# A change to a kernel

A Trainium2 kernel in raw Bass. Each change is traced through the code before it is run; then its result is given, and at the end why.

## The inputs

From the reference program:

~~~python
D_MODEL = 1024
BATCH = 1
SEQ = 256
DEPTH = 2
CHUNK = 64
N_MIXERS = 2
N_SSM_LAYERS = (DEPTH + N_MIXERS - 1) // N_MIXERS
N_ATTN_LAYERS = DEPTH // N_MIXERS
SSM_GROUP = 16
SSM_GROUPS = D_MODEL // SSM_GROUP
SSM_STATE = 64
DT_MIN = 1e-3
DT_MAX = 1e-1
DIFF_HEAD_DIM = 64
DIFF_HEADS = D_MODEL // (2 * DIFF_HEAD_DIM)
V_HEAD_DIM = 2 * DIFF_HEAD_DIM
ROPE_THETA = 10000.0
Q_BLOCK = 128
N_EXPERT_GROUPS = 4
EXPERTS_PER_GROUP = 8
TOP_K = 2
D_EXPERT = D_MODEL // 4
EPS = 1e-6
kernel_name = "hybrid_s5_diffattn_hiermoe_stream"
_drawn_inputs = setup_inputs
def setup_inputs(seed: int = 0) -> dict:
    key = jax.random.key(seed)
    ks = jax.random.split(key, 32)
    f32 = jnp.float32
    def nrm(k, shape, scale):
        return jax.random.normal(k, shape, f32) * scale
    NA, NB, L = N_SSM_LAYERS, N_ATTN_LAYERS, DEPTH
    G, P, HG = SSM_GROUPS, SSM_STATE, SSM_GROUP
    NG, NE, F = N_EXPERT_GROUPS, EXPERTS_PER_GROUP, D_EXPERT
    D = D_MODEL
    n_idx = jnp.arange(P, dtype=f32)
    return {
        'x': nrm(ks[0], (BATCH, SEQ, D), 1.0),
        'norm_mix_g': 1.0 + nrm(ks[1], (L, D), 0.02),
        'norm_ffn_g': 1.0 + nrm(ks[2], (L, D), 0.02),
        'final_norm_g': 1.0 + nrm(ks[3], (D,), 0.02),
        'ssm_w_in': nrm(ks[4], (NA, D, D), D ** -0.5),
        'ssm_lam_re': -0.5 + nrm(ks[5], (NA, G, P), 0.01),
        'ssm_lam_im': math.pi * n_idx + nrm(ks[6], (NA, G, P), 0.01),
        'ssm_log_dt': jax.random.uniform(ks[7], (NA, G), f32, math.log(DT_MIN), math.log(DT_MAX)),
        'ssm_b_re': nrm(ks[8], (NA, G, P, HG), (0.5 / HG) ** 0.5),
        'ssm_b_im': nrm(ks[9], (NA, G, P, HG), (0.5 / HG) ** 0.5),
        'ssm_c_re': nrm(ks[10], (NA, G, HG, P), (0.5 / P) ** 0.5),
        'ssm_c_im': nrm(ks[11], (NA, G, HG, P), (0.5 / P) ** 0.5),
        'ssm_d': nrm(ks[12], (NA, D), 1.0),
        'ssm_w_glu': nrm(ks[13], (NA, D, 2 * D), D ** -0.5),
        'attn_w_qkv': nrm(ks[14], (NB, D, 3 * D), D ** -0.5),
        'attn_lambda_q1': nrm(ks[15], (NB, DIFF_HEAD_DIM), 0.1),
        'attn_lambda_k1': nrm(ks[16], (NB, DIFF_HEAD_DIM), 0.1),
        'attn_lambda_q2': nrm(ks[17], (NB, DIFF_HEAD_DIM), 0.1),
        'attn_lambda_k2': nrm(ks[18], (NB, DIFF_HEAD_DIM), 0.1),
        'attn_subln_g': 1.0 + nrm(ks[19], (NB, V_HEAD_DIM), 0.02),
        'attn_w_o': nrm(ks[20], (NB, D, D), D ** -0.5),
        'moe_w_router_group': nrm(ks[21], (L, D, NG), D ** -0.5),
        'moe_b_router_group': nrm(ks[22], (L, NG), 0.01),
        'moe_w_router_expert': nrm(ks[23], (L, D, NG, NE), D ** -0.5),
        'moe_b_router_expert': nrm(ks[24], (L, NG, NE), 0.01),
        'moe_w_gate': nrm(ks[25], (L, NG, NE, D, F), D ** -0.5),
        'moe_w_up': nrm(ks[26], (L, NG, NE, D, F), D ** -0.5),
        'moe_w_down': nrm(ks[27], (L, NG, NE, F, D), F ** -0.5),
    }
def setup_inputs(seed=0):
    import zlib
    import numpy as np
    out = dict(_drawn_inputs(seed))
    spreads = {}
    factors = {'final_norm_g': 3.013, 'ssm_lam_re': 8.0, 'attn_subln_g': 3.108}
    for name, (base, spread) in spreads.items():
        noise = np.random.default_rng([zlib.crc32(name.encode()), seed]).standard_normal(out[name].shape)
        drawn = base * np.exp(spread * noise) if base else spread * noise
        out[name] = __import__('jax').numpy.asarray(drawn.astype(out[name].dtype))
    for name, factor in factors.items():
        out[name] = (out[name] * factor).astype(out[name].dtype)
    return out
~~~

## The kernel

This version passes the check below. Parts that the changes do not touch are left out, as marked.

~~~python
import math
from contextlib import ExitStack
import numpy as np
import concourse.bass as bass
from concourse import mybir
F32 = mybir.dt.float32
I32 = mybir.dt.int32
BF16 = mybir.dt.bfloat16
ALU = mybir.AluOpType
ACT = mybir.ActivationFunctionType
AX = mybir.AxisListType
P = 128
D = 1024
T = 256
TT = T // P
KD = D // P
EPS = 1e-6
SB = 4
M = T // SB
PAIRS = 32
PC = 32
OCT = 8
H = 8
DH = 64
CHUNK = 64
NG, NE, FE = 4, 8, 256
E = NG * NE
QE = 4
NQ = E // QE
SLOTS = 32
MAXPASS = T // SLOTS
UNIT = 4096
UNITS = 6
NO = -1.0e30
C_ID = 0
C_BEFORE = C_ID + P
C_ONES = C_BEFORE + P
C_SLOT = C_ONES + P
C_SKIP = C_SLOT + T + SLOTS
C_ROPE = C_SKIP + PC
C_STEP = C_ROPE + TT * 4 * 32
C_UPTO = C_STEP + NQ * 7
C_TURN = C_UPTO + 9 * 8
C_N = C_TURN + 1
def constants():
# ... lines 46 to 56 left out
    for tt in range(TT):
        c[:, C_ROPE + 128 * tt:C_ROPE + 128 * (tt + 1)] = rope[tt]
    c[:, C_STEP:C_STEP + NQ * 7] = np.tile(SLOTS * np.arange(1, 8), NQ)
# ... lines 60 to 62 left out
def spread(ap, axis, n):
    a = ap.unsqueeze(axis)
    shape = list(a.shape)
    shape[axis] = n
    return a.to_broadcast(shape)
def build(nc, a, out):
    with ExitStack() as ctx:
        ctx.enter_context(nc.allow_non_contiguous_dma(reason="short runs of the small parameters"))
        def sb(name, shape, dt=F32):
            return ctx.enter_context(nc.sbuf_tensor(name, shape, dt))
        def sem(name):
            return ctx.enter_context(nc.semaphore(name))
        ring = sb("ring", [P, UNITS, UNIT])
# ... lines 76 to 84 left out
        work = sb("work", [P, 18560])
        ps = ctx.enter_context(nc.psum_tensor("ps", [P, 8, 512], F32))
        ident = con[:, C_ID:C_ID + P]
        before = con[:, C_BEFORE:C_BEFORE + P]
        ones = con[:, C_ONES:C_ONES + P]
        def part(off, n):
            return work[:, off:off + n]
        Fw = part(0, 4096).rearrange("p (r c) -> p r c", r=PAIRS)
        W2 = part(4096, 8192).rearrange("p (i r c) -> p i r c", i=2, r=PAIRS)
        X = part(12288, 64 * M).rearrange("p (o i r m) -> p o i r m", o=PAIRS // OCT, i=2, r=OCT)
# ... lines 95 to 126 left out
        lam2 = work[0:32, 12352:13376].rearrange("p (n c) -> p n c", c=P)
        t3 = xr[:, 0, 0:4, :].rearrange("p k q -> p (k q)")
        t4 = xr[:, 0, 4:8, :].rearrange("p k q -> p (k q)")
        decay = ([pre[:, 6144 + 512 * n:6656 + 512 * n] for n in range(2)] +
                 [xr[:, 1, 4 * n:4 * n + 4, :].rearrange("p k q -> p (k q)") for n in range(2)])
        rot1, rot2 = pre[:, 4096:5120], pre[:, 11264:12288]
        sig = part(12288, 1024).rearrange("p (n c) -> p n c", n=2)
        o = 0
        xg = part(o, 1024).rearrange("p (k s) -> p k s", k=KD)
        o += 1024
        sel = part(o, 128).bitcast(BF16).rearrange("p (a s) -> p a s", a=TT)
        o += 128
        scw = part(o, 256).rearrange("p (a s) -> p a s", a=TT)
# ... lines 140 to 184 left out
        atT = gains[:, 0, :].rearrange("p (b n) -> p b n", b=2)
        groups = [(0, 0, 4, 4, 6, 7, 0), (0, 4, 4, 4, 6, 7, 0),
                  (1, 0, 2, 0, 4, 6, 0), (1, 2, 2, 2, 4, 6, 256), (1, 4, 2, 0, 4, 7, 0), (1, 6, 2, 2, 4, 7, 256)]
        exps = [8, 16, 20, 24, 28, 32]
        s_con, s_x, s_lam, s_bc, s_router, s_gain0, s_gain, s_att, s_wo = (
            sem(n) for n in ("con_in", "x_in", "lam_in", "bc_in", "router_in", "gain0_in", "gain_in", "att_in", "wo_in"))
        landed = [sem(f"landed{u}") for u in range(UNITS)]
        used = [sem(f"used{u}") for u in range(UNITS)]
        out_done = sem("out_done")
        dstep, pstep = sem("dve_steps"), sem("pool_steps")
        squares, var_ready, root_ready, normed = (sem(n) for n in ("squares", "var_ready", "root_ready", "normed"))
        hT_psum, hT_ready = sem("hT_psum"), sem("hT_ready")
        mixed = sem("mixed")
# ... lines 198 to 201 left out
        w1_ready, w2_ready, w1_turned, w1T_ready = (sem(n) for n in ("w1_ready", "w2_ready", "w1_turned", "w1T_ready"))
# ... lines 203 to 207 left out
        y_done, g_ready = sem("y_done"), sem("g_ready")
        glu_done, sig_ready, glu_prod = sem("glu_done"), sem("sig_ready"), sem("glu_prod")
        logits_turned, logits_kept = sem("logits_turned"), sem("logits_kept")
        logits_done, gate_sub, gate_exp, mask_ready, pos_done, cum_ready = (
            sem(n) for n in ("logits_done", "gate_sub", "gate_exp", "mask_ready", "pos_done", "cum_ready"))
# ... lines 213 to 215 left out
        gu_done, sil_ready, hid_ready, hid_turned, down_done, y_ready, scattered, x_added = (
            sem(n) for n in ("gu_done", "sil_ready", "hid_ready", "hid_turned", "down_done",
                             "y_ready", "scattered", "x_added"))
        qkv_done, qkv_kept, v_kept, qk_turned, qkT_ready = (
            sem(n) for n in ("qkv_done", "qkv_kept", "v_kept", "qk_turned", "qkT_ready"))
        lam_sum, lam_exp = sem("lam_sum"), sem("lam_exp")
        scores_done, peak_ready, exp_ready, att_ready, att_turned, attT_ready, av_done = (
            sem(n) for n in ("scores_done", "peak_ready", "exp_ready", "att_ready", "att_turned", "attT_ready", "av_done"))
        osq, ovar, oroot, o_ready, o_turned, oT_ready, wo_done = (
            sem(n) for n in ("osq", "ovar", "oroot", "o_ready", "o_turned", "oT_ready", "wo_done"))
        final_ready = sem("final_ready")
        win = [ring[:, u, :].rearrange("p (k n) -> p k n", k=KD) for u in range(UNITS)]
        gu = [ring[:, u, :].rearrange("p (e g k f) -> p e g k f", e=QE, g=2, k=2) for u in range(4)]
        dn = [ring[:, 4 + u, :].rearrange("p (e n) -> p e n", e=QE) for u in range(2)]
        def qround(l, q):
            return l * (NQ + 1) + 1 + q
        MOST = 2 * MAXPASS * NQ
        def passes_of(eng, l, q):
            return (eng.value_load(cum[l][0:1, bass.ds(q + NQ, 1)], min_val=0, max_val=MOST),
                    eng.value_load(cum[l][0:1, bass.ds(q, 1)], min_val=1, max_val=MAXPASS))
        def passes_through(eng, l):
            return eng.value_load(cum[l][0:1, 2 * NQ:2 * NQ + 1], min_val=0, max_val=MOST)
        def stack(copy, half, n):
            quad, j = n // 4, n % 4
            ups = ps[:, 2 * half:2 * half + 2, :].rearrange("p b n -> p (b n)").rearrange("p (c m s) -> p c m s", c=KD // 2, s=SB)
            dst = U4[32 * j:32 * j + 32, :, :].rearrange("p (c a) m -> p c a m", a=4)[:, 4 * half:4 * half + 4, quad, :]
            return copy(dst, ups[32 * quad:32 * quad + 32, :, :, SB - 1 - j])
        def table_of(o):
            pr = slice(OCT * o, OCT * o + OCT)
            high = lambda i: spread(turns8[:, i, :, pr].rearrange("p n r -> p r n"), 3, 8)
            low = lambda i: spread(turns[:, i, 0:8, pr].rearrange("p n r -> p r n"), 2, 8)
            place = lambda i: table[:, i, pr, :].rearrange("p r (h l) -> p r h l", h=8)
            return high, low, place
        block = ctx.enter_context(nc.Block())
        @block.sync
        def _(sp):
            sp.dma_start(x[:], a["x"].rearrange("b (a p) d -> p (b a) d", p=P)).then_inc(s_x, 16)
            sp.dma_start(con[:], a["con"]).then_inc(s_con, 16)
            def columns(u, w, c0, kp):
                src = w.rearrange("(p k) n -> p k n" if kp else "(k p) n -> p k n", k=KD)
                for half in range(2):
                    sp.dma_start(win[u][:, 4 * half:4 * half + 4, :],
                                 src[:, 4 * half:4 * half + 4, c0:c0 + 512]).then_inc(landed[u], 16)
            sp.dma_start(gains[:, 0, :], a["norm_mix_g"][0].partition_broadcast(P)).then_inc(s_gain0, 16)
            columns(0, a["ssm_w_in"][0], 0, True)
# ... lines 261 to 263 left out
            columns(1, a["ssm_w_in"][0], 512, True)
            for l in range(2):
                sp.dma_start(wr[:, l, :, 0:NG], a["moe_w_router_group"][l].rearrange("(p k) n -> p k n", k=KD)).then_inc(s_router, 16)
                sp.dma_start(wr[:, l, :, NG:], a["moe_w_router_expert"][l].rearrange("(p k) g e -> p k (g e)", k=KD)).then_inc(s_router, 16)
                sp.dma_start(rb[:, l, 0:NG], a["moe_b_router_group"][l].partition_broadcast(P)).then_inc(s_router, 16)
                sp.dma_start(rb[:, l, NG:], a["moe_b_router_expert"][l].rearrange("g e -> (g e)").partition_broadcast(P)).then_inc(s_router, 16)
            sp.wait_ge(v_done, 8)
            sp.wait_ge(w1T_ready, 16)
            sp.wait_ge(k_done, 4)
            columns(3, a["ssm_w_glu"][0], 512, False)
            sp.wait_ge(state, 3)
            sp.wait_ge(last_state, 1)
            for u in (2, 4, 5):
                columns(u, a["ssm_w_glu"][0], 512 * (u - 2), False)
            def quartet(l, q):
                def experts(name):
                    w = a[name][l].rearrange("g e r c -> (g e) (r c)")
                    return w[bass.ds(q * QE, QE), :]
                base = l + 1 + before_q
                for u in range(4):
                    sp.wait_ge(used[u], base)
                    for g, name in enumerate(("moe_w_gate", "moe_w_up")):
                        src = experts(name).rearrange("e (p n) -> p e n", p=P)[:, :, 512 * u:512 * u + 512]
                        sp.dma_start(gu[u][:, :, g, :, :].rearrange("p e k f -> p e (k f)"), src).then_inc(landed[u], 16)
                for u in range(2):
                    sp.wait_ge(used[4 + u], base)
                    src = experts("moe_w_down").rearrange("e (k p n) -> p k e n", k=2, p=P)
                    for half in range(2):
                        sp.dma_start(dn[u][:, 2 * half:2 * half + 2, :],
                                     src[:, u, 2 * half:2 * half + 2, :]).then_inc(landed[4 + u], 16)
            for l in range(2):
                before_q = 0 if l == 0 else total
                quartet(l, 0)
                if l == 0:
                    sp.wait_ge(g_ready, 64)
                    sp.wait_ge(mixed, 4)
                    sp.dma_start(wo, a["attn_w_o"][0].rearrange("(k p) n -> p k n", p=P)).then_inc(s_wo, 16)
                sp.wait_ge(cum_ready, l + 1)
                with sp.Fori(1, NQ) as q:
                    before_q, _ = passes_of(sp, l, q)
                    quartet(l, q)
                total = passes_through(sp, l)
                if l == 0:
                    for u in range(UNITS):
                        sp.wait_ge(used[u], total + 1)
                        columns(u, a["attn_w_qkv"][0], 512 * u, True)
            for tt in range(TT):
                sp.wait_ge(final_ready, tt + 1)
                sp.dma_start(out[0, tt * P:(tt + 1) * P, :], xr[:, tt, :, :].rearrange("p k q -> p (k q)")).then_inc(out_done, 16)
            sp.wait_ge(out_done, 32)
        @block.gpsimd
        def _(pool):
            def gain(i, src):
                pool.dma_start(gains[:, i % 2, :], src.partition_broadcast(P)).then_inc(s_gain, 16)
            def pool_link(ins, n):
                ins.then_inc(pstep, 1)
                pool.wait_ge(pstep, n)
# ... lines 321 to 332 left out
            for o in range(PAIRS // OCT):
# ... lines 334 to 336 left out
                for i in range(2):
                    pool.tensor_tensor(v4(t3), pw(0 if i == 0 else 2), cc(0), ALU.mult).then_inc(pstep, 1)
                    pool_link(pool.tensor_tensor(v4(t4), pw(1 if i == 0 else 0), cc(1), ALU.mult), n + 2)
                    for g in range(2):
# ... lines 341 to 359 left out
            for o in range(3):
# ... lines 361 to 370 left out
                pool.sem_inc(state, 1)
            pool.wait_ge(y_done, PAIRS)
            gain(1, a["norm_ffn_g"][0])
            def split(l):
                for i in range(2):
                    pool.wait_ge(part_ready, 3 * l + i + 1)
                    pool.tensor_tensor(xr[:], xr[:], parts[i], ALU.subtract).then_inc(rest_ready, 1)
            split(0)
            for i, g in ((2, a["norm_mix_g"][1]), (3, a["norm_ffn_g"][1]), (4, a["final_norm_g"])):
                pool.wait_ge(s_gain, 16 * (i - 1))
                pool.wait_ge(normed, 2 * (i - 1))
                if i == 4:
                    pool.wait_ge(mixed, 8)
                gain(i, g)
            split(1)
            pool.wait_ge(s_gain, 64)
        @block.scalar
        def _(act):
            def dma(dst, src, s):
                act.dma_start(dst, src).then_inc(s, 16)
            dma(lam[:, 0, :], a["ssm_lam_re"][0].rearrange("(r g) p -> r (g p)", g=2), s_lam)
            dma(lam[:, 1, :], a["ssm_lam_im"][0].rearrange("(r g) p -> r (g p)", g=2), s_lam)
            dma(small[0:32, 0:2], a["ssm_log_dt"][0].rearrange("(r g) -> r g", g=2), s_lam)
            dma(drep[0:8, :], a["ssm_d"][0].rearrange("(c p) -> c p", p=P), s_lam)
            def norm(i):
                for tt in range(TT):
                    act.activation(xr[:, tt, :, :].rearrange("p k q -> p (k q)"), x[:, tt, :], ACT.Square,
                                   accum_out=small[:, 8 + tt:9 + tt]).then_inc(squares, 1)
                act.wait_ge(var_ready, i + 1)
                act.activation(small[:, 12:14], small[:, 10:12], ACT.Sqrt).then_inc(root_ready, 1)
                if i < 4:
                    act.wait_ge(hT_psum, i + 1)
                    for b in range(4):
                        act.copy(hT[:, 2 * b:2 * b + 2, :].rearrange("p k t -> p (k t)"), ps[:, b, :]).then_inc(hT_ready, 1)
# ... lines 405 to 420 left out
            def first(o):
                for i in range(2):
                    for g in range(2):
                        h = slice(64 * g, 64 * g + 64)
                        act.copy(W1[h, i, :, 0, 16 * g:16 * g + 16], Bb[h, i, OCT * o:OCT * o + OCT, :]).then_inc(w1_first, 1)
            def own(half):
                act.wait_ge(k_ready, half + 1)
                for j in range(SB):
                    for r in range(4):
                        kps = ps[32 * r:32 * r + 32, 6 + half, :].rearrange("p (q n) -> p q n", q=KD // 2)
                        dst = Fw[32 * j:32 * j + 32, 16 * half:16 * half + 16, :].rearrange("p (q a) n -> p q a n", a=4)
                        act.copy(dst[:, :, r, 32 * (3 - j):P], kps[:, :, 0:32 * (j + 1)]).then_inc(f_ready, 1)
            act.wait_ge(u_done, 4)
            act.wait_ge(normed, 2)
# ... lines 435 to 455 left out
            for b in range(4):
                act.wait_ge(y_done, 8 * b + 8)
                for n in range(16):
                    quad, s = n // 4, n % 4
                    src = ps[32 * s:32 * s + 32, b, :].rearrange("p (c a m) -> p c a m", c=2, a=4)[:, :, quad, :]
                    dst = gT[32 * quad:32 * quad + 32, 2 * b:2 * b + 2, :].rearrange("p c (m s) -> p c m s", s=SB)[:, :, :, s]
                    act.activation(dst, src, ACT.Gelu_apprx_tanh).then_inc(g_ready, 1)
            for n in range(4):
                act.wait_ge(glu_done, n + 1)
                if n >= 1:
                    act.wait_ge(mixed, n)
                act.activation(sig[:, 0, :], ps[:, 5 + 2 * (n % 2), :], ACT.Sigmoid).then_inc(sig_ready, 1)
            def moe(l):
                act.wait_ge(logits_turned, l + 1)
                act.copy(lgT[0:NG + E, :], ps[0:NG + E, 4, 0:T]).then_inc(logits_kept, 1)
                act.copy(parts[0], xr[:]).then_inc(part_ready, 1)
                act.wait_ge(gate_sub, 2 * l + 1)
                act.activation(rt[:, 8:16], rt[:, 8:16], ACT.Exp).then_inc(gate_exp, 1)
                act.wait_ge(gate_sub, 2 * l + 2)
                act.activation(rt[:, 128:144], rt[:, 128:144], ACT.Exp).then_inc(gate_exp, 1)
                for i in range(2):
                    act.wait_ge(rest_ready, 2 * l + i + 1)
                    act.copy(parts[i + 1], xr[:]).then_inc(part_ready, 1)
                act.wait_ge(cum_ready, l + 1)
                with act.Fori(0, NQ) as q:
                    n0, passes = passes_of(act, l, q)
                    with act.Fori(0, passes) as p:
                        n = n0 + p
                        act.wait_ge(sw_turned, n + 1)
                        act.copy(kept[:, bass.ds(p, 1), 256:512].rearrange("p n c -> p (n c)"), ps[:, 3, 0:256]).then_inc(sw_ready, 1)
                        act.wait_ge(gathered, 2 * n + 2)
                        act.copy(xg[:, 4:8, :].rearrange("p k s -> p (k s)"), ps[:, 1, :]).then_inc(xg_ready, 1)
                        act.wait_ge(gu_done, n + 1)
                        act.activation(sil, ps[:, 2, 0:256], ACT.Silu).then_inc(sil_ready, 1)
                    with act.Fori(0, passes) as p:
                        n = n0 + p
                        act.wait_ge(sw_ready, n + 1)
                        act.wait_ge(scattered, 2 * n + 1)
                        act.copy(swT, kept[:, bass.ds(p, 1), 256:512].rearrange("p n c -> p (n c)")).then_inc(back_ready, 1)
                        act.wait_ge(down_done, n + 2)
                        act.copy(yy[:, 0:512], ps[:, 4, :]).then_inc(y_ready, 1)
                total = passes_through(act, l)
                act.wait_ge(x_added, 2 * total + 2)
# ... lines 499 to 507 left out
            def keep_v(tt):
                for c in range(4, 6):
                    act.wait_ge(qkv_done, 6 * tt + c + 1)
                    act.copy(vv[:, tt, 512 * c - 2048:512 * c - 1536], ps[:, c if tt == 0 else c % 2, :]).then_inc(v_kept, 1)
            def keep_qk(tt, c):
                act.wait_ge(qk_turned, 4 * tt + c + 1)
                act.copy(qk[:, 4 * c:4 * c + 4, tt * P:(tt + 1) * P],
                         ps[:, (6 if tt == 0 else 2) + c % 2, :].rearrange("p (h t) -> p h t", h=4)).then_inc(qkT_ready, 1)
# ... lines 516 to 528 left out
            def keep_att(g):
                act.wait_ge(att_turned, g + 1)
                if g >= 2:
                    act.wait_ge(av_done, g - 1)
                act.copy(atT[:, g % 2, :], ps[:, groups[g][4], :]).then_inc(attT_ready, 1)
            def keep_o(n):
                act.wait_ge(av_done, (1, 2, 4, 6)[n])
                act.copy(osb[n // 2][:, 512 * (n % 2):512 * (n % 2) + 512], ps[:, (7, 7, 6, 7)[n], :]).then_inc(osq, 1)
            def root_o(b):
                act.wait_ge(ovar, b + 1)
                act.activation(asm[:, 32 + 8 * b:40 + 8 * b], asm[:, 16 + 8 * b:24 + 8 * b], ACT.Sqrt).then_inc(oroot, 1)
            def keep_oT(b, c, bank):
                act.wait_ge(o_turned, 2 * b + c + 1)
                act.copy(oT[:, 4 * c:4 * c + 4, b * P:(b + 1) * P],
                         ps[:, bank, :].rearrange("p (h t) -> p h t", h=4)).then_inc(oT_ready, 1)
# ... lines 544 to 577 left out
        def _(dve):
            count = [0]
            def link(ins):
                count[0] += 1
                ins.then_inc(dstep, 1)
                dve.wait_ge(dstep, count[0])
# ... lines 584 to 603 left out
            L = lambda n: lam[:, n, :]
            V = lambda n: lam2[:, n, :]
# ... lines 606 to 610 left out
            MAGIC = 1.5 * 2.0 ** 23
# ... lines 612 to 619 left out
            PI_IN = 3.1415925
# ... lines 621 to 644 left out
            TP = ps[:, 6, 0:192].rearrange("p (n r) -> p n r", n=6)
# ... lines 646 to 658 left out
            def cmul(dst, n, v, w):
                s = [t1[:, 128 * k:128 * k + 32 * n].rearrange("p (n r) -> p n r", n=n) for k in range(4)]
                TTo(s[0], v(0), w(0), ALU.mult)
                TTo(s[1], v(1), w(1), ALU.mult)
                TTo(s[2], v(0), w(1), ALU.mult)
                link(TTo(s[3], v(1), w(0), ALU.mult))
                TTo(dst(0), s[0], s[1], ALU.subtract)
                link(TTo(dst(1), s[2], s[3], ALU.add))
            def powers(table, lo, n, by, base):
                cmul(lambda i: table[:, i, lo:lo + n, :], n,
                     lambda i: table[:, i, base:base + n, :], lambda i: spread(table[:, i, by, :], 1, n))
            def to_one(table, n):
                s = [t[:, 0:32 * n].rearrange("p (n r) -> p n r", n=n) for t in (t1, t2)]
                v = [table[:, i, 1:n + 1, :] for i in range(2)]
                TTo(s[0], v[0], v[0], ALU.mult)
                link(TTo(s[1], v[1], v[1], ALU.mult))
                link(TTo(s[0], s[0], s[1], ALU.add))
                link(TS(s[0], s[0], -0.5, 1.5, ALU.mult, ALU.add))
                TTo(v[0], v[0], s[0], ALU.mult)
                link(TTo(v[1], v[1], s[0], ALU.mult))
# ... lines 679 to 729 left out
            def tabulate(o):
                high, low, place = table_of(o)
                for i, op in enumerate((ALU.subtract, ALU.add)):
                    TTo(v8(t1), high(0), low(i), ALU.mult)
                    link(TTo(v8(t2), high(1), low(1 - i), ALU.mult))
                    link(TTo(place(i), v8(t1), v8(t2), op))
                dve.sem_inc(table_ready, 1)
# ... lines 737 to 770 left out
            def skips(half):
                dve.wait_ge(k_done, 2 * half + 2)
                taps = ps[:, 6 + half, :].rearrange("p (q n) -> p q n", q=KD // 2)[:, :, 0:PC]
                TTo(taps, taps, skip[:, 4 * half:4 * half + 4, :], ALU.add).then_inc(k_ready, 1)
# ... lines 775 to 788 left out
            def first_best(dst, v, n, best, tmp, least):
                link(RED(best, v, AX.X, ALU.max))
                link(TTo(tmp, v, spread(best, 2, n), ALU.is_equal))
                link(STT(tmp, tmp, -16.0, spread(con[:, C_SLOT:C_SLOT + n], 1, TT), ALU.mult, ALU.add))
                link(RED(least, tmp, AX.X, ALU.min))
                link(TTo(dst, tmp, spread(least, 2, n), ALU.is_equal))
            def moe(l):
# ... lines 796 to 861 left out
                def choose(q, p, builds):
                    for tt in range(TT):
                        TTo(sel4(sel)[:, tt], spread(slot1[:, tt, strip(q)], 2, SLOTS),
                            spread(con[:, slots(p)], 1, QE), ALU.is_equal).then_inc(sel_built, 1)
                    dve.wait_ge(sel_built, 2 * builds)
                    for tt in range(TT):
                        TTo(sel4(scw)[:, tt], sel4(sel)[:, tt],
                            spread(comb[:, tt, strip(q)], 2, SLOTS), ALU.mult).then_inc(sel_ready, 1)
# ... lines 870 to 872 left out
                with dve.Fori(0, NQ) as q:
                    n0, passes = passes_of(dve, l, q)
                    built = n0 + q + (NQ + 1) * l
                    with dve.Fori(0, passes) as p:
# ... lines 877 to 883 left out
                        dve.wait_ge(hid_turned, n + 1)
                        dve.tensor_copy(kept[:, bass.ds(p, 1), 0:256].rearrange("p n c -> p (n c)"), ps[:, 3, 256:512]).then_inc(hidT_kept, 1)
                    dve.wait_ge(hidT_kept, n0 + 2)
                    dve.wait_ge(down_done, n0 + 1)
                    dve.tensor_copy(hidT, kept[:, 0, 0:256]).then_inc(down_ready, 1)
                    dve.wait_ge(sel_ready, 2 * (built + passes) + 3)
                    choose(q + 1, 0, built + passes + 2)
                    with dve.Fori(0, passes) as p:
                        n = n0 + p
                        dve.wait_ge(down_done, n + 2)
                        dve.tensor_copy(yy[:, 512:1024], ps[:, 5, :]).then_inc(y_ready, 1)
                        dve.tensor_copy(hidT, kept[:, bass.ds(p + 1, 1), 0:256].rearrange("p n c -> p (n c)")).then_inc(down_ready, 1)
                        for tt in range(TT):
                            dve.wait_ge(scattered, 2 * n + 2 + tt)
# ... lines 898 to 911 left out
            def rotate(tt, c):
                cs = con[:, C_ROPE + 128 * tt:C_ROPE + 128 * tt + 64]
                sn = con[:, C_ROPE + 128 * tt + 64:C_ROPE + 128 * tt + 128]
                i = 4 * tt + c
                dve.wait_ge(qkv_done, 6 * tt + c + 1)
                if i:
                    dve.wait_ge(qkv_kept, i)
# ... lines 919 to 921 left out
                ra, rc = (v.rearrange("p (h n) -> p h n", h=8) for v in (rope1, rope2))
                TTo(ra, src, spread(cs, 1, 8), ALU.mult).then_inc(dstep, 1)
                TTo(rc[:, :, 0:32], src[:, :, 32:64], spread(sn[:, 0:32], 1, 8), ALU.mult).then_inc(dstep, 1)
                count[0] += 2
                link(TTo(rc[:, :, 32:64], src[:, :, 0:32], spread(sn[:, 32:64], 1, 8), ALU.mult))
                TTo(nat[:, c % 2, :], rope1, rope2, ALU.add).then_inc(qkv_kept, 1)
            def peak(g):
                b, _, heads, sbank, _, _, _ = groups[g]
                keys = P * (b + 1)
                row = soft_row[:, g % 2, :]
                dve.wait_ge(scores_done, g + 1)
                sv = ps[:, sbank:sbank + 2, :].rearrange("p j (h n) -> p j h n", h=heads)
                for j in range(2):
                    ins = dve.memset(sv[0:CHUNK, j, :, keys - CHUNK:keys], NO)
                link(ins)
                link(RED(row[:, 0:2 * heads].rearrange("p (j h) -> p j h", j=2), sv, AX.X, ALU.max))
                TS(row[:, 8:8 + 2 * heads], row[:, 0:2 * heads], -(DH ** -0.5), None, ALU.mult).then_inc(peak_ready, 1)
# ... lines 939 to 955 left out
            def norm_o(b):
                hv = osb[b].rearrange("p (h e) -> p h e", h=H)
                sqv = osq2.rearrange("p (h e) -> p h e", h=H)
                dve.wait_ge(osq, 2 * b + 2)
                dve.wait_ge(qkv_kept, 8)
                link(TTo(sqv, hv, hv, ALU.mult))
                link(RED(asm[:, 16 + 8 * b:24 + 8 * b], sqv, AX.X, ALU.add))
                TS(asm[:, 16 + 8 * b:24 + 8 * b], asm[:, 16 + 8 * b:24 + 8 * b], 1.0 / P, EPS, ALU.mult, ALU.add).then_inc(ovar, 1)
                dve.wait_ge(oroot, b + 1)
                link(dve.reciprocal(asm[:, 32 + 8 * b:40 + 8 * b], asm[:, 32 + 8 * b:40 + 8 * b]))
                link(TTo(hv, hv, spread(asm[:, 32 + 8 * b:40 + 8 * b], 2, P), ALU.mult))
                TTo(hv, hv, spread(subg, 1, H), ALU.mult).then_inc(o_ready, 1)
            def add_mix(n, bank):
                b, c = n // 2, n % 2
                dve.wait_ge(wo_done, n + 1)
                TTo(x[:, b, 512 * c:512 * c + 512], x[:, b, 512 * c:512 * c + 512], ps[:, bank, :], ALU.add).then_inc(mixed, 1)
            for c in range(4):
                rotate(0, c)
# ... lines 974 to 999 left out
        def _(pe):
            mm = pe.matmul
            def turn(i):
                pe.wait_ge(normed, 2 * i + 2)
                for k in range(KD):
                    for tt in range(TT):
                        ins = pe.transpose(ps[:, k // 2, 256 * (k % 2) + P * tt:256 * (k % 2) + P * tt + P], xr[:, tt, k, :], ident)
                ins.then_inc(hT_psum, 1)
# ... lines 1008 to 1011 left out
            for c in range(KD):
                if c % 4 == 0:
                    pe.wait_ge(landed[c // 4], 32)
                if c == 0:
                    pe.wait_ge(hT_ready, 4)
# ... lines 1017 to 1037 left out
            def taps(o):
                pe.wait_ge(w2_ready, o + 1)
                for r in range(OCT):
                    pair = OCT * o + r
                    q = slice(32 * (pair % 4), 32 * (pair % 4) + 32)
                    at0 = P * (pair // 4 % 4)
                    for lo, hi, tap in ((0, PC, Cb), (PC, P, W2)):
                        for i in range(2):
                            ins = mm(ps[q, 6 + pair // 16, at0 + lo:at0 + hi], W1[:, i, r, 0, :], tap[:, i, pair, 0:hi - lo],
                                     start=(i == 0), stop=(i == 1))
                ins.then_inc(k_done, 1)
            for o in range(PAIRS // OCT):
                pe.wait_ge(w1_first, 4 * o + 4)
                if o == 0:
                    pe.wait_ge(w1_ready, 1)
                taps(o)
                pe.wait_ge(w1_ready, o + 1)
                if o == 0:
                    pe.wait_ge(u4_ready, 32)
                else:
                    pe.wait_ge(w1T_ready, 4 * o)
                for i in range(2):
                    for r in range(OCT):
# ... lines 1061 to 1073 left out
            def y(pair):
                return ps[:, pair // 8, 64 * (pair % 8):64 * (pair % 8) + 64]
            for o in range(4):
                pe.wait_ge(f_ready, 16 if o < 2 else 32)
                for r in range(OCT * o, OCT * o + OCT):
                    mm(y(r), Fw[:, r, :], U4[:, r, :], start=(r % 8 == 0), stop=False, skip_group_check=True)
# ... lines 1080 to 1083 left out
                for r in range(OCT):
                    for i in range(2):
                        ins = mm(y(OCT * o + r), W2[:, i, OCT * o + r, :], X[:, o, i, r, :], start=False, stop=(i == 1),
                                 skip_group_check=True)
                    ins.then_inc(y_done, 1)
            for n in range(4):
                tt, c = n // 2, n % 2
                if n >= 2:
                    pe.wait_ge(mixed, n - 1)
                for half in range(2):
                    u = 2 + 2 * half + c
                    pe.wait_ge(landed[u], 32)
                    for k in range(KD):
                        if n == 0 and half == 0 and k % 2 == 0:
                            pe.wait_ge(g_ready, 8 * k + 16)
                        ins = mm(ps[:, 4 + 2 * (n % 2) + half, :], gT[:, k, tt * P:(tt + 1) * P], win[u][:, k, :],
                                 start=(k == 0), stop=(k == KD - 1))
                    if n >= 2:
                        if half == 0:
                            ins.then_inc(used[u], 1)
                ins.then_inc(glu_done, 1)
                if n == 3:
# ... lines 1106 to 1108 left out
            def moe(l):
# ... lines 1110 to 1120 left out
                mm(ps[:, 5, 160:192], before, msk[:, 1, :], start=True, stop=False)
                mm(ps[:, 5, 160:192], ones, msk[:, 0, :], start=False, stop=True)
                mm(ps[:, 5, 192:224], ones, msk[:, 0, :], start=True, stop=False)
                mm(ps[:, 5, 192:224], ones, msk[:, 1, :], start=False, stop=True).then_inc(pos_done, 1)
                pe.wait_ge(cum_ready, l + 1)
                pe.wait_ge(part_ready, 3 * l + 3)
                with pe.Fori(0, NQ) as q:
                    n0, passes = passes_of(pe, l, q)
                    rounds = (q + (qround(l, 0) + 1)) * 32
                    with pe.Fori(0, passes) as p:
                        n = n0 + p
                        pe.wait_ge(sel_ready, 2 * (n + q) + (2 * (NQ + 1) * l + 3))
                        pe.wait_ge(hidT_kept, n + 1)
                        for tt in range(TT):
                            ins = pe.transpose(ps[:, 3, P * tt:P * tt + P], scw[:, tt, :], ident)
                        ins.then_inc(sw_turned, 1)
# ... lines 1137 to 1145 left out
                        for k in range(KD):
                            if k % 2 == 0:
                                pe.wait_ge(landed[k // 2], rounds)
                            for e in range(QE):
                                s = slice(32 * e, 32 * e + 32)
                                ins = mm(ps[s, 2, :], xg[:, k, s], gu[k // 2][:, e, :, k % 2, :],
                                         start=(k == 0), stop=(k == KD - 1))
                            if k % 2 == 1 and k < KD - 1:
                                ins.then_inc(used[k // 2], 1)
                        ins.then_inc(gu_done, 1)
                        pe.wait_ge(gu_done, n + 1)
                        pe.wait_ge(hid_ready, n + 1)
                        pe.wait_ge(sw_ready, n + 1)
                        pe.transpose(ps[:, 3, 256:384], hid[:, 0:P], ident).then_inc(used[3], 1)
                        pe.transpose(ps[:, 3, 384:512], hid[:, P:2 * P], ident).then_inc(hid_turned, 1)
                    with pe.Fori(0, passes) as p:
                        n = n0 + p
                        pe.wait_ge(down_ready, n + 1 + (q + NQ * l))
                        pe.wait_ge(y_ready, 2 * n + 1)
                        for k in range(2):
                            pe.wait_ge(landed[4 + k], rounds)
                            for half in range(2):
                                for e in range(QE):
                                    s = slice(32 * e, 32 * e + 32)
                                    ins = mm(ps[s, 4 + half, :], hidT[:, P * k + 32 * e:P * k + 32 * e + 32],
                                             dn[k][:, e, 512 * half:512 * half + 512], start=(k == 0), stop=(k == 1))
                            if k == 0:
                                ins.then_inc(used[4], 1)
                        ins.then_inc(down_done, 1)
                        pe.wait_ge(back_ready, n + 1)
                        pe.wait_ge(y_ready, 2 * n + 3)
                        pe.wait_ge(x_added, 2 * n + 2)
                        for tt in range(TT):
                            for half in range(2):
                                ins = mm(ps[:, (6 if tt else 0) + half, :], swT[:, P * tt:P * tt + P],
                                         yy[:, 512 * half:512 * half + 512], start=True, stop=True)
                                if tt == 0 and half == 0:
                                    ins.then_inc(used[5], 1)
                            ins.then_inc(scattered, 1)
            turn(1)
            moe(0)
            turn(2)
            def project(tt, c):
                pe.wait_ge(landed[c], 32 * (NQ + 2))
                if tt:
                    if c in (0, 1):
                        pe.wait_ge(qkv_kept, 2)
                    elif c in (2, 3):
                        pe.wait_ge(qkv_kept, 3 + c)
                    else:
                        pe.wait_ge(qkv_kept, 3 + c)
                for k in range(KD):
                    ins = mm(ps[:, c if tt == 0 else c % 2, :], hT[:, k, tt * P:(tt + 1) * P], win[c][:, k, :],
                             start=(k == 0), stop=(k == KD - 1))
                ins.then_inc(qkv_done, 1)
            def turn_qk(tt, c):
                i = 4 * tt + c
                pe.wait_ge(qkv_kept, i + 1)
                if i in (2, 3, 6, 7):
                    pe.wait_ge(qkT_ready, i - 1)
                for h in range(4):
                    ins = pe.transpose(ps[:, (6 if tt == 0 else 2) + c % 2, P * h:P * h + P], nat[:, c % 2, P * h:P * h + P], ident)
                ins.then_inc(qk_turned, 1)
            def scores(g):
                b, h0, heads, sbank, _, _, _ = groups[g]
                keys = P * (b + 1)
                pe.wait_ge(qkT_ready, 4 * (b + 1))
                if g in (1, 4, 5):
                    pe.wait_ge(exp_ready, exps[0 if g == 1 else g - 2])
                for h in range(heads):
                    for j in range(2):
                        s = slice(64 * j, 64 * j + 64)
                        ins = mm(ps[:, sbank + j, keys * h:keys * h + keys], qk[s, h0 + h, b * P:(b + 1) * P],
                                 qk[s, 8 + h0 + h, 0:keys], start=True, stop=True)
                ins.then_inc(scores_done, 1)
            def turn_att(g):
                pe.wait_ge(att_ready, g + 1)
                if g:
                    pe.wait_ge(attT_ready, g)
                for n in range(4):
                    ins = pe.transpose(ps[:, groups[g][4], P * n:P * n + P], at[:, P * n:P * n + P], ident)
                ins.then_inc(att_turned, 1)
# ... lines 1228 to 1241 left out
            def turn_o(b, c, bank):
                pe.wait_ge(o_ready, b + 1)
                if b == 0 and c == 1:
                    pe.wait_ge(oT_ready, 1)
                for h in range(4):
                    ins = pe.transpose(ps[:, bank, P * h:P * h + P], osb[b][:, 512 * c + P * h:512 * c + P * h + P], ident)
                ins.then_inc(o_turned, 1)
            def out_proj(n, bank):
                b, c = n // 2, n % 2
                pe.wait_ge(s_wo, 16)
                pe.wait_ge(oT_ready, 2 * b + 2)
                if n:
                    pe.wait_ge(mixed, 4 + min(n, 2))
                for k in range(KD):
                    ins = mm(ps[:, bank, :], oT[:, k, b * P:(b + 1) * P], wo[:, k, 512 * c:512 * c + 512],
                             start=(k == 0), stop=(k == KD - 1))
                ins.then_inc(wo_done, 1)
            pe.wait_ge(hT_ready, 12)
            project(0, 0)
# ... lines 1261 to 1280 left out
            values(1)
            project(1, 3)
            turn_qk(1, 2)
            project(1, 4)
            turn_qk(1, 3)
            project(1, 5)
            pe.wait_ge(qkv_done, 12)
            for u in range(UNITS):
                pe.sem_inc(used[u], 1)
            pe.wait_ge(v_kept, 4)
            scores(2)
            scores(3)
            turn_att(2)
            turn_o(0, 0, 5)
            values(2)
# ... lines 1296 to 1312 left out
_INS = ['x', 'norm_mix_g', 'norm_ffn_g', 'final_norm_g', 'ssm_w_in', 'ssm_lam_re', 'ssm_lam_im', 'ssm_log_dt',
# ... lines 1314 to 1316 left out
def kernel(**inputs):
    import concourse.bacc as bacc
    from concourse.bass_utils import run_bass_kernel_spmd as run
    nc = bacc.Bacc("TRN2", target_bir_lowering=False, num_devices=1)
    arrays = {"in_con": constants()}
    for name in _INS:
        arrays["in_" + name] = np.ascontiguousarray(inputs[name])
    aps = {n[3:]: nc.dram_tensor(n, v.shape, mybir.dt.from_np(v.dtype), kind="ExternalInput").ap() for n, v in arrays.items()}
    out = nc.dram_tensor("out", (1, T, D), F32, kind="ExternalOutput").ap()
    build(nc, aps, out)
    return run(nc, [arrays], core_ids=[0]).results[0]["out"]
~~~

## The check

Each version is built for the chip and then run in the instruction-level simulator with its race detector on. The run must end, and the outputs must be finite and agree with the reference within bounds. A version can fail by a data race, a semaphore race, a deadlock, NaN or inf, wrong values, a read of memory that it has not written, or a refusal by the build. The simulator fills memory that was never written with NaN and refuses most reads of bytes that still belong to an earlier tile.

## Change 1, to the kernel above

~~~diff
--- before.py
+++ after.py
@@ -130,7 +130,7 @@
         decay = ([pre[:, 6144 + 512 * n:6656 + 512 * n] for n in range(2)] +
                  [xr[:, 1, 4 * n:4 * n + 4, :].rearrange("p k q -> p (k q)") for n in range(2)])
         rot1, rot2 = pre[:, 4096:5120], pre[:, 11264:12288]
-        sig = part(12288, 1024).rearrange("p (n c) -> p n c", n=2)
+        sig = part(0, 1024).rearrange("p (n c) -> p n c", n=2)
         o = 0
         xg = part(o, 1024).rearrange("p (k s) -> p k s", k=KD)
         o += 1024
@@ -188,7 +188,7 @@
         exps = [8, 16, 20, 24, 28, 32]
         s_con, s_x, s_lam, s_bc, s_router, s_gain0, s_gain, s_att, s_wo = (
             sem(n) for n in ("con_in", "x_in", "lam_in", "bc_in", "router_in", "gain0_in", "gain_in", "att_in", "wo_in"))
-        landed = [sem(f"landed{u}") for u in range(UNITS)]
+        landed = [sem(f"landed{u}") for u in range(UNITS + 2)]
         used = [sem(f"used{u}") for u in range(UNITS)]
         out_done = sem("out_done")
         dstep, pstep = sem("dve_steps"), sem("pool_steps")
@@ -226,7 +226,11 @@
         final_ready = sem("final_ready")
         win = [ring[:, u, :].rearrange("p (k n) -> p k n", k=KD) for u in range(UNITS)]
         gu = [ring[:, u, :].rearrange("p (e g k f) -> p e g k f", e=QE, g=2, k=2) for u in range(4)]
-        dn = [ring[:, 4 + u, :].rearrange("p (e n) -> p e n", e=QE) for u in range(2)]
+        dn = [[v.rearrange("p (e n) -> p e n", e=QE) for v in place]
+              for place in ([ring[:, 4, :], ring[:, 5, :]], [part(10208, UNIT), part(10208 + UNIT, UNIT)])]
+        def down_at(l, odd):
+            place = 1 - (l + odd) % 2
+            return dn[place], landed[4 + 2 * place:6 + 2 * place], place
         def qround(l, q):
             return l * (NQ + 1) + 1 + q
         MOST = 2 * MAXPASS * NQ
@@ -267,6 +271,27 @@
                 sp.dma_start(wr[:, l, :, NG:], a["moe_w_router_expert"][l].rearrange("(p k) g e -> p k (g e)", k=KD)).then_inc(s_router, 16)
                 sp.dma_start(rb[:, l, 0:NG], a["moe_b_router_group"][l].partition_broadcast(P)).then_inc(s_router, 16)
                 sp.dma_start(rb[:, l, NG:], a["moe_b_router_expert"][l].rearrange("g e -> (g e)").partition_broadcast(P)).then_inc(s_router, 16)
+            def experts(name, l, q):
+                w = a[name][l].rearrange("g e r c -> (g e) (r c)")
+                return w[bass.ds(q * QE, QE), :]
+            def gate_up(l, q, u):
+                for g, name in enumerate(("moe_w_gate", "moe_w_up")):
+                    src = experts(name, l, q).rearrange("e (p n) -> p e n", p=P)[:, :, 512 * u:512 * u + 512]
+                    sp.dma_start(gu[u][:, :, g, :, :].rearrange("p e k f -> p e (k f)"), src).then_inc(landed[u], 16)
+            def down(l, q, odd, u):
+                dst, here, _ = down_at(l, odd)
+                src = experts("moe_w_down", l, q).rearrange("e (k p n) -> p k e n", k=2, p=P)
+                for half in range(2):
+                    sp.dma_start(dst[u][:, 2 * half:2 * half + 2, :],
+                                 src[:, u, 2 * half:2 * half + 2, :]).then_inc(here[u], 16)
+            def gate_ups(l, q):
+                before_q, _ = passes_of(sp, l, q)
+                for u in range(4):
+                    sp.wait_ge(used[u], 1 + before_q)
+                    gate_up(l, q, u)
+            for u in range(2):
+                sp.wait_ge(used[u], 1)
+                gate_up(0, 0, u)
             sp.wait_ge(v_done, 8)
             sp.wait_ge(w1T_ready, 16)
             sp.wait_ge(k_done, 4)
@@ -275,38 +300,46 @@
             sp.wait_ge(last_state, 1)
             for u in (2, 4, 5):
                 columns(u, a["ssm_w_glu"][0], 512 * (u - 2), False)
-            def quartet(l, q):
-                def experts(name):
-                    w = a[name][l].rearrange("g e r c -> (g e) (r c)")
-                    return w[bass.ds(q * QE, QE), :]
-                base = l + 1 + before_q
-                for u in range(4):
-                    sp.wait_ge(used[u], base)
-                    for g, name in enumerate(("moe_w_gate", "moe_w_up")):
-                        src = experts(name).rearrange("e (p n) -> p e n", p=P)[:, :, 512 * u:512 * u + 512]
-                        sp.dma_start(gu[u][:, :, g, :, :].rearrange("p e k f -> p e (k f)"), src).then_inc(landed[u], 16)
-                for u in range(2):
-                    sp.wait_ge(used[4 + u], base)
-                    src = experts("moe_w_down").rearrange("e (k p n) -> p k e n", k=2, p=P)
-                    for half in range(2):
-                        sp.dma_start(dn[u][:, 2 * half:2 * half + 2, :],
-                                     src[:, u, 2 * half:2 * half + 2, :]).then_inc(landed[4 + u], 16)
             for l in range(2):
-                before_q = 0 if l == 0 else total
-                quartet(l, 0)
                 if l == 0:
-                    sp.wait_ge(g_ready, 64)
-                    sp.wait_ge(mixed, 4)
+                    sp.wait_ge(y_done, PAIRS)
+                    for u in range(2):
+                        down(0, 0, 0, u)
+                    for u in range(2, 4):
+                        sp.wait_ge(used[u], 1)
+                        gate_up(0, 0, u)
+                    for u in range(2):
+                        sp.wait_ge(used[4 + u], 1)
+                        down(0, 1, 1, u)
+                else:
+                    for u in range(4):
+                        sp.wait_ge(qkv_done, 7 + u)
+                        gate_up(1, 0, u)
+                    for u in range(2):
+                        sp.wait_ge(qkv_done, 11 + u)
+                        down(1, 0, 0, u)
+                    sp.wait_ge(wo_done, 4)
+                    for u in range(2):
+                        down(1, 1, 1, u)
+                sp.wait_ge(cum_ready, l + 1)
+                gate_ups(l, 1)
+                with sp.Fori(1, NQ // 2) as h:
+                    for odd in range(2):
+                        q = 2 * h + odd
+                        through, _ = passes_of(sp, l, q - 1)
+                        sp.wait_ge(down_done, through + 1)
+                        for u in range(2):
+                            down(l, q, odd, u)
+                        gate_ups(l, q)
+                if l == 0:
+                    total = passes_through(sp, 0)
+                    for u in range(UNITS):
+                        if u < 4:
+                            sp.wait_ge(used[u], total + 1)
+                        elif u == 4:
+                            sp.wait_ge(down_done, total + 1)
+                        columns(u, a["attn_w_qkv"][0], 512 * u, True)
                     sp.dma_start(wo, a["attn_w_o"][0].rearrange("(k p) n -> p k n", p=P)).then_inc(s_wo, 16)
-                sp.wait_ge(cum_ready, l + 1)
-                with sp.Fori(1, NQ) as q:
-                    before_q, _ = passes_of(sp, l, q)
-                    quartet(l, q)
-                total = passes_through(sp, l)
-                if l == 0:
-                    for u in range(UNITS):
-                        sp.wait_ge(used[u], total + 1)
-                        columns(u, a["attn_w_qkv"][0], 512 * u, True)
             for tt in range(TT):
                 sp.wait_ge(final_ready, tt + 1)
                 sp.dma_start(out[0, tt * P:(tt + 1) * P, :], xr[:, tt, :, :].rearrange("p k q -> p (k q)")).then_inc(out_done, 16)
@@ -1047,11 +1080,9 @@
                                      start=(i == 0), stop=(i == 1))
                 ins.then_inc(k_done, 1)
             for o in range(PAIRS // OCT):
+                pe.wait_ge(w1_ready, o + 1)
                 pe.wait_ge(w1_first, 4 * o + 4)
-                if o == 0:
-                    pe.wait_ge(w1_ready, 1)
                 taps(o)
-                pe.wait_ge(w1_ready, o + 1)
                 if o == 0:
                     pe.wait_ge(u4_ready, 32)
                 else:
@@ -1124,9 +1155,13 @@
                 mm(ps[:, 5, 192:224], ones, msk[:, 1, :], start=False, stop=True).then_inc(pos_done, 1)
                 pe.wait_ge(cum_ready, l + 1)
                 pe.wait_ge(part_ready, 3 * l + 3)
-                with pe.Fori(0, NQ) as q:
+                with pe.Fori(0, NQ // 2) as h:
+                  for odd in range(2):
+                    q = 2 * h + odd
                     n0, passes = passes_of(pe, l, q)
                     rounds = (q + (qround(l, 0) + 1)) * 32
+                    dn_here, dn_landed, place = down_at(l, odd)
+                    dn_rounds = (h + (4 * l + 1 if place else 5 * l + 2)) * 32
                     with pe.Fori(0, passes) as p:
                         n = n0 + p
                         pe.wait_ge(sel_ready, 2 * (n + q) + (2 * (NQ + 1) * l + 3))
@@ -1163,14 +1198,12 @@
                         pe.wait_ge(down_ready, n + 1 + (q + NQ * l))
                         pe.wait_ge(y_ready, 2 * n + 1)
                         for k in range(2):
-                            pe.wait_ge(landed[4 + k], rounds)
+                            pe.wait_ge(dn_landed[k], dn_rounds)
                             for half in range(2):
                                 for e in range(QE):
                                     s = slice(32 * e, 32 * e + 32)
                                     ins = mm(ps[s, 4 + half, :], hidT[:, P * k + 32 * e:P * k + 32 * e + 32],
-                                             dn[k][:, e, 512 * half:512 * half + 512], start=(k == 0), stop=(k == 1))
-                            if k == 0:
-                                ins.then_inc(used[4], 1)
+                                             dn_here[k][:, e, 512 * half:512 * half + 512], start=(k == 0), stop=(k == 1))
                         ins.then_inc(down_done, 1)
                         pe.wait_ge(back_ready, n + 1)
                         pe.wait_ge(y_ready, 2 * n + 3)
@@ -1179,14 +1212,12 @@
                             for half in range(2):
                                 ins = mm(ps[:, (6 if tt else 0) + half, :], swT[:, P * tt:P * tt + P],
                                          yy[:, 512 * half:512 * half + 512], start=True, stop=True)
-                                if tt == 0 and half == 0:
-                                    ins.then_inc(used[5], 1)
                             ins.then_inc(scattered, 1)
             turn(1)
             moe(0)
             turn(2)
             def project(tt, c):
-                pe.wait_ge(landed[c], 32 * (NQ + 2))
+                pe.wait_ge(landed[c], 32 * (NQ + 2 if c < 4 else NQ // 2 + 2))
                 if tt:
                     if c in (0, 1):
                         pe.wait_ge(qkv_kept, 2)
@@ -1284,9 +1315,6 @@
             project(1, 4)
             turn_qk(1, 3)
             project(1, 5)
-            pe.wait_ge(qkv_done, 12)
-            for u in range(UNITS):
-                pe.sem_inc(used[u], 1)
             pe.wait_ge(v_kept, 4)
             scores(2)
             scores(3)
~~~

### Trace

1. The diff, in order.
 - `sig` moves from `part(12288, 1024)` to `part(0, 1024)`.
 - `landed` grows to 8 semaphores.
 - `dn` gets two places: place 0 is ring units 4 and 5, place 1 is work columns 10208..14304 and 14304..18400. `down_at(l, odd)` picks the place and its two landed semaphores.
 - SP: new helpers `experts`, `gate_up`, `down`, `gate_ups`; early loads into units 0 and 1; `quartet` removed; new waits on `y_done`, `qkv_done`, `wo_done`, `down_done`; the `wo` load moves behind the qkv columns.
 - PE taps loop: `w1_ready >= o + 1` now stands before `taps(o)`.
 - PE moe: q loop becomes h times two unrolled bodies, with `dn_rounds`; `used[4]` and `used[5]` increments removed.
 - `project` waits a new count for units 4 and 5; the `used` increments after `qkv_done >= 12` are removed.

2. Space and parity. `work` has 18560 columns and place 1 ends at 18400, inside it. `place = 1 - (l + odd) % 2` gives layer 0: even q place 1, odd q place 0; layer 1: even q place 0, odd q place 1. SP and PE call the same function, so they agree. `landed[6:8]` exists, since the list has 8 entries.

3. Landed counts for units 0..3. `landed[0]` gets 32 from `ssm_w_in`, then 32 per quartet. PE's `rounds` for l=0, q=0 is (0+1+1)*32 = 64, which matches; q=7 gives 288. The qkv columns bring 320 = 32*(NQ+2). Layer 1, q=0: (0+10+1)*32 = 352. All match.

4. Landed counts for the down weights.
 - Layer 0, place 1: (h+1)*32, so 32 at h=0 and 128 at h=3, and nothing else loads through `landed[6]`.
 - Layer 0, place 0: (h+2)*32, so 64 at h=0, after the 32 from `columns(4)`; 160 at h=3. qkv brings 192, and `project` waits 32*(4+2) = 192.
 - Layer 1, place 0: (h+7)*32, 224 at h=0. Place 1: (h+5)*32, 160 at h=0 after four earlier rounds.
 Every count is exact. Can a later load fill an earlier wait, which the Trainium skill's DMA page warns of for two DMAs in flight on one semaphore? Each next round on a unit is issued only after a PE read of the previous one, and that read itself waited for the full count. The two halves of one round are both included in the 32. No false pass results.

5. Reuse of down buffers. SP for q=2 loads the place of q=0 after `through, _ = passes_of(sp, l, q - 1)` and `down_done >= through + 1`. `through` is the number of passes before q=1. DVE's `down_done >= n0 + 1` precedes pass n0 and ACT's `n + 2` follows pass n, so the semaphore starts one ahead, and `through + 1` means that all q=0 down matmuls completed. The middle trip q=5 waits for the passes through q=3, and q=7 for those through q=5. The increment rides on the last matmul, and matmuls complete in program order by the skill's TensorE page. Reads of the other place never meet this write.

6. Reuse of gate and up buffers. In layer 0 `used[u]` is 1 before the passes and gains one per pass. `gate_ups` waits `1 + before_q`. In layer 1 the old extra increment after qkv is gone, so the value is 1 + total + local passes, and `before_q` from `cum[1]` includes total, as the layer-independent `n0` waits require. The same constant 1 is right for both layers. For q=0 of layer 1 the replacement is `qkv_done >= 7 + u`, and `project(1, u)` increments to exactly 7+u in ascending order (DVE's wait `6 * tt + c + 1` confirms it). Units 4 and 5 use 11 and 12. Each ring unit is wholly occupied by its qkv columns until then, so no other tile hides there.

7. `used[4]`, `used[5]`: do waits remain that need the removed increments? Only `sp.wait_ge(used[4 + u], 1)` in layer 0 remains, fed from the glu phase (partly in the unprinted lines behind `if n == 3`). The qkv columns of units 4 and 5 stand behind `down_done >= total + 1`, which covers q=7's read of place 0.

8. Place 1 against the S5 phase. It covers the end of `W2` (4096..12288) and `X` (12288..16384). `down(0, 0, 0, u)` comes after `y_done >= PAIRS`, and the 32nd increment is on the last reader of both. What lies at 16384..18400 and where `gT` lies is left out; `gT` is written and read after `y_done`, so an overlap there would race. SBUF is nearly full, and `hT` has the same shape, but the printed lines do not settle it.

9. `sig` at column 0 lies over `Fw`. ACT writes it after `glu_done >= 1`, which PE raises after every `Fw` read. `xg` shares the bytes, but its first write in moe follows the whole mix. That is ordered, again provided `gT` is not there.

10. Place 1 against `wo` and the moe buffers. The old code loaded `wo`, 8192 columns, before moe(0) and kept it through attention, so its range was free of moe and attention tiles. Place 1 is also 8192 wide, which suggests the same range; the definition is left out. `wo` is now issued after `down_done >= total + 1`, so place 1 is no longer read. `down(1, 1, 1, u)` waits for `wo_done >= 4`, the last reader of `wo`. PE's `s_wo >= 16` still covers the landing.

11. Early `gate_up(0, 0, 0..1)`. Does another tile live in units 0 and 1 during the S5 phase? `pre` spans 12288 columns, three units; `columns(2..5)` carry the waits on `k_done`, `w1T_ready` and `state`, so the overlays sit in units 2..5. `used[0]` and `used[1]` must rise from the unprinted PE lines before SP can issue `columns(3)`; if they rose only after glu, SP would stall. The last printed wait for those units in the S5 phase is the projection's, by `c // 4`, the natural place for the increment.

12. Circular waits. SP issues gate and up for q=1 before the down load of q=2; PE in q=1 needs the down load of q=1, issued before the loop. Layer 1, q=1 down waits for `wo_done`, whose `wo` load was issued earlier on SP. That chain advances. For taps, `w1_ready >= o+1` was already required right after `taps(o)`; moving it ahead hangs only if its producer needs `k_done` of the same `o`. DVE's `skips(half)` waits `k_done` 2 and 4, and its place among the weight steps is left out; `first(o)` does not need `taps(o)`.

13. Build rules. The matmul operands are still SBUF slices of the same shape and dtype, and the DMA destinations step partitions only in dim 0. `2 * h + odd` stays affine, and `gate_ups(l, 1)` merely uses a constant index.

14. Forecast: every printed count and reuse closes. The riskiest new access is the down load into work 10208..18400, closed by `sp.wait_ge(y_done, PAIRS)` and later by `sp.wait_ge(wo_done, 4)`. What remains is an unseen overlap with `gT` (race) or an unseen order around `w1_ready` (hang). A pass is the likelier result.

Verdict before the run: it passes the check (chance of passing: 77 in 100).

### Result

The version passed the check.

## Why change 1 passed

A near version failed with a data race:

~~~text
RaceCondition: Single-core race (core 0)
WRITE(work) without proper synchronization with prior op WRITE(work) that updates landed6 to 32, but this WRITE only waited on landed6 >= 0. The prior op is SDMA packets on HWDGE queue of SP (qSPDynamicHW) engines 0,1,2,3,4,5,6,7,8,9,10,11,12,13,14,15 (#32 on engine 0).
Prior Instruction I-92 :  SP DMACopy out=[dt.float32@work_set+12256:[[18560, 128], [1024, 2], [1, 1024]]] in=[dt.float32@in_moe_w_down_set+524288:[[1024, 128], [262144, 2], [1, 1024]]] queue=qSPDynamicHW mode=Copy oob_is_err=True cce_op=AluOpType.bypass single_packet=False ant_dge_precooked=True  update:S[landed6]+=16
[cut]
~~~

From that version to this one:

~~~diff
--- before.py
+++ after.py
@@ -131,5 +131,5 @@
                  [xr[:, 1, 4 * n:4 * n + 4, :].rearrange("p k q -> p (k q)") for n in range(2)])
         rot1, rot2 = pre[:, 4096:5120], pre[:, 11264:12288]
-        sig = part(12288, 1024).rearrange("p (n c) -> p n c", n=2)
+        sig = part(0, 1024).rearrange("p (n c) -> p n c", n=2)
         o = 0
         xg = part(o, 1024).rearrange("p (k s) -> p k s", k=KD)
@@ -1081,9 +1081,7 @@
                 ins.then_inc(k_done, 1)
             for o in range(PAIRS // OCT):
+                pe.wait_ge(w1_ready, o + 1)
                 pe.wait_ge(w1_first, 4 * o + 4)
-                if o == 0:
-                    pe.wait_ge(w1_ready, 1)
                 taps(o)
-                pe.wait_ge(w1_ready, o + 1)
                 if o == 0:
                     pe.wait_ge(u4_ready, 32)
~~~

The new place 1 is `part(10208, UNIT)` and `part(10208 + UNIT, UNIT)`, work columns 10208 to 18400. SP issues `down(0, 0, 0, u)` there right after `sp.wait_ge(y_done, PAIRS)`, while the GLU phase is still to run. That wait retires the `X` and `W2` reads, but does not cover anything the GLU writes.

The near version kept `sig = part(12288, 1024)`. Its I-92 is the second half of `down(0, 0, 0, 0)`: out offset 12256 = 10208 + 2048, two rows of 1024, so columns 12256 to 14304. All of `sig` (12288 to 13312) lies inside. The cut message does not name the later writer; it is likely ACT's `act.activation(sig[:, 0, :], ...)`, which waits for `glu_done` and never for `landed[6]`, matching "only waited on landed6 >= 0".

`sig = part(0, 1024)` takes the scratch out of the destination. It lands on `Fw`, whose reads precede `glu_done`. The deciding rule comes from the message and the code: an engine's write to bytes that an earlier SP DMA writes needs a wait that shows that DMA complete. The DMA page likewise names the completion semaphore as the available ordering.

In the kernel before the change no down weights went into `work`, and the `wo` load stood behind `sp.wait_ge(mixed, 4)`. The moved `w1_ready` wait is not tied to this message; its own effect alone was not run.

On a chip. No chip run of this version is shown, and a pass in the simulator leaves that open.

The trace in hindsight. The forecast was right. Step 9 decided most of it: `sig` over `Fw` is ordered by `glu_done`. The recount agrees: down waits of 32, 64, 224 and 160 at h=0, qkv at 192 and 320, place 1 ending at 18400. Steps 8 and 9 never set the GLU scratch against place 1, so they missed that with the old `sig` columns 12288 to 13312 would have been written twice without order, and step 14 credits only `y_done` and the later `wo_done`, not the move of `sig`. Steps 7, 8, 10, 11 and 12 rested partly on left-out lines: the increments of `used[4]` and `used[5]` in the GLU phase (the printed ones there raise only `used[2]` and `used[3]`), `gT`, the place of `wo`, the overlays of `pre`, and the producer of `w1_ready`. The pass settles those doubts for the simulator only.

To carry over. When a prefetch is moved earlier into a shared work area, compare its column range with every scratch tile written between the new issue point and the old one, not only with the tiles whose last read the new wait covers.
